# A change to a kernel

A Trainium2 kernel in Tile. Each change is traced through the code before it is run; then its result is given, and at the end why.

## The inputs

From the reference program:

~~~python
D_MODEL = 1024
BATCH = 1
SEQ = 256
DEPTH = 1
MOBA_HEADS = 8
MOBA_HEAD_DIM = 128
MOBA_WIDTH = MOBA_HEADS * MOBA_HEAD_DIM
MOBA_BLOCK = 256
MOBA_TOPK = 3
MOBA_QCHUNK = 32
ROPE_DIM = MOBA_HEAD_DIM // 4
ROPE_THETA = 500000.0
GLA_HEADS = 4
GLA_KEY_DIM = D_MODEL // 2
GLA_VAL_DIM = D_MODEL
GLA_DK = GLA_KEY_DIM // GLA_HEADS
GLA_DV = GLA_VAL_DIM // GLA_HEADS
GLA_GATE_RANK = 16
GLA_GATE_NORMALIZER = 16.0
GLA_CHUNK = 64
N_EXPERTS = 32
TOP_K = 4
D_EXPERT = D_MODEL
SWIGLU_ALPHA = 1.702
SWIGLU_LIMIT = 7.0
EXPERT_ROW_BLOCK = 128
RMS_EPS = 1e-5
N_BRANCHES = 2
IN_SPLITS = (MOBA_WIDTH, MOBA_WIDTH, MOBA_WIDTH, GLA_KEY_DIM, GLA_KEY_DIM, GLA_VAL_DIM, GLA_VAL_DIM, GLA_GATE_RANK, D_MODEL, D_MODEL)
N_IN = 3 * MOBA_WIDTH + 2 * GLA_KEY_DIM + 2 * GLA_VAL_DIM + GLA_GATE_RANK + N_BRANCHES * D_MODEL
kernel_name = "hybrid_moba_gla_moe_adaln_block"
_first_inputs = setup_inputs
_narrow_inputs = setup_inputs
~~~

The reference program's inputs, by name, type and shape:

~~~text
x: float32 [1, 256, 1024]
c: float32 [1, 1024]
w_ada: float32 [1, 1024, 6144]
b_ada: float32 [1, 6144]
norm1_w: float32 [1, 1024]
w_in: float32 [1, 1024, 8208]
gla_gate_w: float32 [1, 16, 512]
gla_gate_b: float32 [1, 512]
gla_norm_w: float32 [1, 256]
w_o_moba: float32 [1, 1024, 1024]
w_o_gla: float32 [1, 1024, 1024]
b_merge: float32 [1, 2048]
w_out: float32 [1, 1024, 1024]
norm2_w: float32 [1, 1024]
w_router: float32 [1, 1024, 32]
b_router: float32 [1, 32]
w_exp_in: float32 [1, 32, 1024, 2048]
b_exp_in: float32 [1, 32, 2048]
w_exp_out: float32 [1, 32, 1024, 1024]
b_exp_out: float32 [1, 32, 1024]
final_norm_w: float32 [1024]
~~~

## The kernel

This version passes the check below. Parts that the changes do not touch are left out, as marked.

~~~python
from contextlib import ExitStack
import numpy as np
import concourse.bass as bass
import concourse.tile as tile
from concourse import mybir
from concourse.bass import ds
from concourse._compat import with_exitstack
F32 = mybir.dt.float32
F32R = mybir.dt.float32r
I32 = mybir.dt.int32
AF = mybir.ActivationFunctionType
OP = mybir.AluOpType
AX = mybir.AxisListType
PSUM = bass.MemoryType.PSUM
T, D = 256, 1024
NH, DH = 8, 128
GH, GDK, GDV = 4, 128, 256
NE, FE = 32, 1024
SL = 64
NR = T // SL - 1
# ... lines 21 to 29 stand in the diff
    0, 1024, 2048, 3072, 3584, 4096, 5120, 6144, 6160, 7184)
K_ID, K_HALF, K_SLOT = 0, 128, 256
K_OH = K_SLOT + T
K_N = K_OH + NE
GLV = (16, 8, 4, 2, 1, 0)
M_CAU, M_TRI, M_GLA = 0, 128, 256
M_COS = M_GLA + 128 * len(GLV)
M_SIN = M_COS + T
M_SEG = M_SIN + T
M_N = M_SEG + 64
NIT = NR * NE
# ... lines 41 to 47 stand in the diff
    g = np.zeros((128, L_N), np.float32)
    p = np.arange(128)
    t[:, K_ID:K_ID + 128] = np.eye(128)
    t[:, K_HALF:K_HALF + 128] = ((p[:, None] // 32) % 2) == (p[None, :] // 64)
    t[:, K_SLOT:K_SLOT + T] = np.arange(T)[None, :] - BIG
    t[:, K_OH:K_OH + NE] = (p[:, None] % 32) == np.arange(NE)[None, :]
    m[:, M_TRI:M_TRI + 128] = p[:, None] < p[None, :]
# ... lines 55 to 67 left out
    m[:, M_SEG] = 0.0
    m[:, M_SEG + 32] = 0.0
    j = np.arange(NIT)
    g[:, L_E:L_E + NIT] = j % NE
    g[:, L_ROW:L_ROW + NIT] = SL * (1 + j // NE)
    g[:, L_IDX] = p + 1.0
    return {"tab": t, "mtab": m, "ltab": g}
# ... lines 75 to 81 stand in the diff
    return {"vec": np.ascontiguousarray(vec.T), "xf": np.ascontiguousarray(xf)}
@with_exitstack
def layer(ctx, tc, a, out, dbg=None):
    nc = tc.nc
    V, S, G, PE = nc.vector, nc.scalar, nc.gpsimd, nc.tensor
    dbg = dbg or {}
    w_ada = a["w_ada"][0]
    w_in, w_exp_in, w_exp_out = a["w_in"][0], a["w_exp_in"][0], a["w_exp_out"][0]
# ... lines 90 to 95 left out
    const = ctx.enter_context(tc.tile_pool(name="const", bufs=1))
    ring = ctx.enter_context(tc.tile_pool(name="ring", bufs=NRING))
    units = ctx.enter_context(tc.tile_pool(name="units", bufs=NU))
    def unit(dt=F32):
        return units.tile([128, 2, T], dt, name="u")
    def flat(u):
        return u.rearrange("p a b -> p (a b)")
    def wtile(view, pool=None):
        wt = (pool or ring).tile([128, 2048], F32, name="w")
        tv = wt.rearrange("p (k n) -> p k n", k=view.shape[1])
        nc.sync.dma_start(tv, view)
        return tv
    def kview(w, c0, c1, k0, k1):
        return w.rearrange("(k p) n -> p k n", p=128)[:, k0:k1, c0:c1]
    vec = const.tile([128, R_N], F32, name="vec")
    S.dma_start(vec, a["vec"])
    kt = const.tile([128, K_N], F32, name="kt")
    ident = kt[:, K_ID:K_ID + 128]
    ones = const.tile([128, 128], F32, name="ones")
    V.memset(ones, 1.0)
    epst = const.tile([128, 1], F32, name="epst")
    V.memset(epst, EPS)
    modT = const.tile([128, 6, 8], F32, name="modT")
    bc = [128, 2, NE]
# ... lines 120 to 122 left out
    items = const.tile([1, 256], I32, name="items")
    nmore = const.tile([1, 1], I32, name="nmore")
    rs2 = const.tile([128, 2], F32, name="rs2")
    h2h, h2l, y = {}, {}, {}
    braw, second = [], []
    with ExitStack() as mx:
        psm = mx.enter_context(tc.tile_pool(name="psm", bufs=1, space=PSUM))
# ... lines 130 to 137 stand in the diff
        spare = ["b", "b", "c", "c", "c"]
        def bank(n):
            return psm.tile([128, 512], F32, name="ps_" + n, bufs={"a": 3, "b": 2, "c": 3}[n])
        def view2(ps):
            return ps.rearrange("p (b t) -> p b t", b=2)
        room = {"lv": 2, "e2": 2, "sc": 2, "rp": 1, "acc": 1}
        def take(n):
# ... lines 145 to 149 left out
        class Bank:
            def __init__(self):
                self.n = spare.pop(0)
                self.t = bank(self.n)
            def free(self):
                spare.append(self.n)
# ... lines 156 to 159 left out
        eng = {"P": 0.0, "V": 0.0, "S": 0.0, "G": 0.0, "D": 0.0}
# ... lines 161 to 171 left out
        def next_load():
            if loads:
                ld = loads.pop(0)
                ld.tv = ld.emit()
                ld.ready = use("D", 3.0, eng["P"] + 2.0)
                seen_.append(ld)
        def queue(emit, uses):
            loads.append(Load(emit, uses))
            return loads[-1]
        def chunk(wmat, c0):
            return [queue(lambda i=i: wtile(kview(wmat, c0, c0 + 512, 4 * i, 4 * i + 4)), 4) for i in range(2)]
        def ada_block(j, i):
            def emit():
                wa = ring.tile([128, 4, 2, 256], F32, name="w")
                for k in range(0, 4, 2):
                    for v in range(2):
                        nc.sync.dma_start(wa[:, k:k + 2, v], kview(w_ada, D * v + 256 * j, D * v + 256 * j + 256,
# ... lines 189 to 191 left out
        def first_block(j, n0, n1):
            def emit():
                wa = ring.tile([128, 2, 2, 512], F32, name="w")
                for n in range(n0, n1):
                    nc.sync.dma_start(wa[:, n - n0],
                                      kview(w_in, C_GQ + 512 * n, C_GQ + 512 * n + 512, 2 * j, 2 * j + 2))
# ... lines 198 to 202 left out
        for j in range(4):
            la.append([ada_block(j, i) for i in range(2)])
            lw.append([first_block(j, 0, 2), first_block(j, 2, 3)])
        l_ada = {v: [] for v in range(2, 6)}
        def ada_loads(v, n):
            for _ in range(n):
                i = len(l_ada[v])
                l_ada[v].append(queue(lambda i=i: wtile(kview(w_ada, D * v, D * v + D, 2 * i, 2 * i + 2)), 2))
        l_gr, l_gb, l_ga, l_qk, l_v, l_og, l_om, l_ow = [], [], [], {}, {}, [], [], []
        l_gv = chunk(w_in, C_GV + 512)
        for v, lst, c0 in ((4, l_gr, C_GR), (3, l_gb, C_GB), (2, l_ga, C_GA)):
            for i in range(2):
                lst.append(chunk(w_in, c0 + 512 * i))
                if v > 2:
                    ada_loads(v, 2)
        for u in range(4):
            for nm, c0 in (("q", C_MQ), ("k", C_MK)):
                l_qk[nm, u] = queue(lambda c=c0 + 256 * u: wtile(kview(w_in, c, c + 256, 0, 8)), 4)
# ... lines 221 to 223 left out
        for lst, w in ((l_og, "w_o_gla"), (l_om, "w_o_moba"), (l_ow, "w_out")):
            lst.extend(chunk(a[w][0], 512 * i) for i in range(2))
        first = [queue(lambda i=i: wtile(kview(w_exp_in[0], 0, 2048, i, i + 1)), 1) for i in range(8)]
        def load_x():
            r = []
            for u in range(4):
                r.append(unit())
# ... lines 231 to 235 left out
        wr = mwork.tile([128, 8, NE], F32, name="wr")
        mt = mwork.tile([128, M_N], F32, name="mt")
        cact = mwork.tile([128, 8], F32, name="cact")
        S.activation(cact, vec[:, R_C:R_C + 8], AF.Sigmoid)
        V.tensor_mul(cact, cact, vec[:, R_C:R_C + 8])
        sx = []
        for u in range(4):
            sx.append(unit())
            S.activation(sx[u], x0[u], AF.Square)
            if u:
                G.tensor_tensor(sx[0], sx[0], sx[u], op=OP.add)
# ... lines 247 to 249 left out
        rst = unit()[:, 0]
        S.activation(rst, pn_.t[:, 0:T], AF.Sqrt, bias=epst, scale=1.0 / D)
        pn_.free()
        rstb = rst[:, None, :].to_broadcast([128, 2, T])
        def split_hi(wv):
            wh = split.tile([128, 2, 256], F32R, name="wh")
            wl = split.tile([128, 2, 256], F32R, name="wl")
            S.copy(wh, wv)
            return wh, wl
        def split_lo(wv, wh, wl, pool_lo):
            (G if pool_lo else V).tensor_tensor(wl, wv, wh.bitcast(F32), op=OP.subtract)
        def quarter(ps, wh, wl, i, ah, al, tokens_out, between=None):
            for b in range(2):
                if b and between:
                    between()
                o = ps[:, 256 * b:256 * b + 256]
                bs = slice(128 * b, 128 * b + 128)
                for kk in range(2):
                    k = 2 * i + kk
                    h_, l_ = ah[i][:, kk], al[i][:, kk]
                    for n, (ww, aa) in enumerate(((wh, h_), (wh, l_), (wl, h_))):
                        lhsT, rhs = (aa[:, bs], ww[:, kk]) if tokens_out else (ww[:, kk, bs], aa)
                        PE.matmul(o, lhsT, rhs, start=(b + k + n == 0), stop=(k == 7 and n == 2),
                                  skip_group_check=True)
        jobs, active, due, ready, want, done_at, pend_ = [], [], [], {}, {}, [], []
        slot_ = {"n": 0}
        def product(wv, ah, al, evac, tokens_out=False, pool_lo=(1, 3)):
            st = {}
            def hi(i):
# ... lines 279 to 281 left out
                pend_.append([use("S", 0.53, max(free, wv(i)[1].ready))])
            def lo(i):
                p = next(p for p in pend_ if len(p) == 1)
                p.append((use("G", 1.25, p[0]) if i in pool_lo else use("V", 0.61, p[0])) + 0.1)
                split_lo(wv(i)[0], *st[i], i in pool_lo)
                wv(i)[1].used()
            def mm(i):
                if i == 0:
                    st["ps"] = bank("a")
                use("P", 0.65, pend_.pop(0)[1])
                quarter(st["ps"], *st[i], i, ah, al, tokens_out, side)
                done_at.append(use("P", 0.65))
                if i == 3:
                    due.append((slot_["n"] + 1, lambda: evac(view2(st["ps"]))))
            for i in range(4):
                jobs.append((lambda i=i: hi(i), lambda i=i: lo(i), lambda i=i: mm(i)))
# ... lines 298 to 302 left out
        def at(f):
            jobs.append((None, None, f))
# ... lines 305 to 349 left out
        hf, hh, hl, xn = [], [], [], []
        acc = {}
        def ada_steps(j, k0, k1):
            for k in range(k0, k1):
                ld = la[j][k // 4]
                w, ck = ld.tv[:, k % 4], cact[:, k:k + 1]
                if k == 0:
                    acc[j] = unit()
                    V.tensor_scalar(acc[j], w, ck, None, op0=OP.mult)
                else:
                    V.scalar_tensor_tensor(acc[j], w, ck, acc[j], op0=OP.mult, op1=OP.add)
                ld.used()
        def norm_unit(j):
            tp = Bank()
            for i in range(4):
                cs = slice(128 * i, 128 * i + 128)
                PE.matmul(tp.t[:, i:i + 1], flat(acc[j])[:, cs], ones[:, 0:1], start=True, stop=True)
            js = slice(2 * j, 2 * j + 2)
            V.tensor_tensor(modT[:, 0:2, js], tp.t[:, 0:4].rearrange("p (v b) -> p v b", v=2),
                            vec[:, R_AD:R_AD + 16].rearrange("p (v k) -> p v k", v=2)[:, :, js], op=OP.add)
# ... lines 370 to 377 stand in the diff
                                op0=OP.mult, op1=OP.add)
                S.activation(hh[j][:, b], xn[j][:, b], AF.Identity, scale=s1[:, k:k + 1], bias=modT[:, 0, k:k + 1])
            V.tensor_tensor(hl[j], hf[j], hh[j].bitcast(F32), op=OP.subtract)
            tap2("hT", j, hf[j])
        gq = gla.tile([128, GH, T], F32, name="gq")
        gk = gla.tile([128, GH, T], F32, name="gk")
        bT = gla.tile([128, GH, T], F32, name="bT")
        ST = late.tile([128, GH, 3, 128], F32, name="ST")
        G.memset(ST, 0.0)
        dseg = ST[:, :, 0::2, :]
        gv, raw, gt, ga = [], [], [], []
        def ev_gv(p):
            gv.append(unit())
            V.tensor_copy(gv[-1], p)
            use("V", 0.62, eng["P"])
        def first_evac(n):
            if n < 4:
                S.activation((gq if n < 2 else gk)[:, 2 * (n % 2):2 * (n % 2) + 2], view2(pb[n]), AF.Copy,
                             scale=GDK ** -0.5 if n < 2 else 1.0)
            else:
                ev_gv(view2(pb[n]))
            if n >= 3:
                spare.append("c")
        def decay():
            room["lv"] -= 2
            glT = unit()
            V.tensor_copy(glT[0:16, 0], gl_bank.t[0:16, 0:T])
            gl_bank.free()
            mn = gla.tile([128, GH, T], F32, name="g4", bufs=2)
            ab = gla.tile([128, GH, T], F32, name="g4", bufs=2)
            yield {"V": 0.35}, "P"
            bks = []
            for h2 in range(2):
                bks.append((yield from take_bank()))
                for h in range(2):
                    hd = 2 * h2 + h
                    PE.matmul(bks[h2].t[:, 256 * h:256 * h + 256], flat(gw)[0:16, 128 * hd:128 * hd + 128],
                              glT[0:16, 0], start=True, stop=True)
            yield {"P": 1.8}, "VS"
            for h2 in range(2):
                for h in range(2):
                    hd = 2 * h2 + h
                    gb = vec[:, R_GB + hd:R_GB + hd + 1]
                    pz = bks[h2].t[:, 256 * h:256 * h + 256]
                    V.tensor_scalar(mn[:, hd], pz, gb, 0.0, op0=OP.add, op1=OP.min)
                    S.activation(ab[:, hd], pz, AF.Abs, bias=gb)
                bks[h2].free()
                yield {"V": 0.7, "S": 0.7}, "VS"
            S.activation(ab, ab, AF.Exp, scale=-1.0)
            yield {"S": 2.3}, "S"
            S.activation(ab, ab, AF.Ln, bias=1.0)
            yield {"S": 2.3}, "G"
            V.tensor_sub(mn, mn, ab)
            yield {"V": 1.1}, "V"
            for h in range(GH):
                V.tensor_tensor_scan(bT[:, h], ones[:, 0:1].to_broadcast([128, T]), mn[:, h], 0.0,
                                     op0=OP.mult, op1=OP.add)
# ... lines 435 to 440 left out
        V.reciprocal(rst, rst)
        ada_steps(0, 6, 8)
        for u in range(4):
            xn.append(unit())
            G.tensor_tensor(xn[u], x0[u], rstb, op=OP.mult)
        gw, wgl = unit(), unit()
        S.dma_start(flat(wgl)[:, 0:128].rearrange("p (k n) -> p k n", k=8), kview(w_in, C_GL, C_GL + 16, 0, 8))
        S.dma_start(flat(gw)[0:16], a["gla_gate_w"][0])
        pb = []
        for n in range(nb_):
            pb.append(bank("a" if n < 3 else "c"))
# ... lines 452 to 456 left out
        for j in range(4):
            if j == 1:
                S.dma_start(mt, a["mtab"])
                S.dma_start(kt, a["tab"])
                S.dma_start(wr, a["w_router"][0].rearrange("(k p) e -> p k e", p=128))
            sp_ = []
            for n in range(nb_ + AHEAD):
                if n < nb_:
                    ld = lw[j][n // 4]
                    wv = ld.tv[:, n // 2 % 2, :, 256 * (n % 2):256 * (n % 2) + 256]
                    sp_.append(split_hi(wv))
# ... lines 468 to 472 left out
                if m_ >= 0:
                    quarter(pb[m_], *sp_[m_], j, hh, hl, blocks[m_][1])
                if m_ == nb_ - 3:
                    for k in range(2 * j, 2 * j + 2):
                        PE.matmul(gl_bank.t[0:16, 0:T], flat(wgl)[:, 16 * k:16 * k + 16], hf[j][:, k % 2],
# ... lines 478 to 485 left out
        for e in eng:
            eng[e] = {"D": -9.0}.get(e, 0.0)
        for ld in seen_:
            ld.ready = 0.0 if ld in sum(lw + la, []) else use("D", 3.0)
        left = {128, 64, 32, 16, 8, 4, 2, 1, 0}
        def level(l):
            ql, qr = gk, gq
            if l:
# ... lines 494 to 497 left out
                qk = gla.tile([128, GH, T], F32, name="g4", bufs=2)
                qv = qk.rearrange("p h (n s l) -> p (h n) s l", s=2, l=l)
                bm = bv[:, :, 0, l - 1:l].to_broadcast([128, nb, l])
                kv = gk.rearrange("p h (n s l) -> p (h n) s l", s=2, l=l)
                qq = gq.rearrange("p h (n s l) -> p (h n) s l", s=2, l=l)
                G.tensor_tensor(qv[:, :, 0, :], bm, bv[:, :, 0, :], op=OP.subtract)
                V.tensor_tensor(qv[:, :, 1, :], bv[:, :, 1, :], bm, op=OP.subtract)
                yield {"V": 0.6, "G": 0.95}, "S"
                S.activation(qk, qk, AF.Exp, scale=1.0 / 16.0)
                yield {"S": 0.95}, "GV"
                G.tensor_tensor(qv[:, :, 0, :], qv[:, :, 0, :], kv[:, :, 0, :], op=OP.mult)
                V.tensor_mul(qv[:, :, 1, :], qv[:, :, 1, :], qq[:, :, 1, :])
                yield {"V": 0.6, "G": 0.95}, "P"
# ... lines 511 to 561 left out
        def gla_out(hp):
# ... lines 563 to 595 left out
            for hh_ in range(2):
# ... lines 597 to 600 left out
                yield {"G": 1.25}, "V" if hh_ == 0 else "S"
            give("e2")
            for hh_ in range(2):
                h = 2 * hp + hh_
                obh[h] = unit(F32R)
                obl[h] = unit(F32R)
                S.copy(obh[h], gv[h])
# ... lines 608 to 610 left out
        def ev_gr(p, u):
            raw.append(unit())
            V.tensor_copy(raw[u], p)
            use("V", 0.62, eng["P"])
        def ev_gate(p, u, col, out_, tl):
            out_.append(tl())
            for b in range(2):
                S.activation(out_[u][:, b], p[:, b], AF.Identity, bias=vec[:, col + 2 * u + b:col + 2 * u + b + 1])
            use("S", 0.66, eng["P"])
        def gates():
            while len(raw) < 4:
                yield {}, ""
            for u in range(4):
# ... lines 624 to 626 left out
                S.activation(sig, raw[u], AF.Sigmoid)
                for b in range(2):
                    V.scalar_tensor_tensor(raw[u][:, b], raw[u][:, b], vec[:, R_GN + b:R_GN + b + 1], sig[:, b],
                                           op0=OP.mult, op1=OP.mult)
# ... lines 631 to 635 left out
            for out_ in (gt, ga):
                for u in range(4):
# ... lines 638 to 640 left out
                    S.activation(out_[u], out_[u], AF.Sigmoid)
                    yield {"S": 0.6}, ""
        def gtile():
            return late.tile([128, 2, T], F32, name="gt", bufs=8)
        def ada_chain(v):
            yield from take("acc")
            acc_ = late.tile([128, D], F32, name="acc")
            for i in range(8):
# ... lines 649 to 653 left out
                if i == 0:
                    V.tensor_scalar(acc_, w, ck, None, op0=OP.mult)
                else:
                    V.scalar_tensor_tensor(acc_, w, ck, acc_, op0=OP.mult, op1=OP.add)
# ... lines 658 to 665 left out
            V.tensor_add(modT[:, v], bk.t[:, 0:8], vec[:, R_AD + 8 * v:R_AD + 8 * v + 8])
# ... lines 667 to 674 left out
        active.append(dec)
        active.append(act_gates)
        active.extend(outs_)
        active.append(ada_run)
        for u in range(2, 4):
            product(half_of(l_gv, u), hh, hl, ev_gv, tokens_out=True, pool_lo=PLO)
        for u in range(4):
            product(half_of(l_gr[u // 2], u), hh, hl, lambda p, u=u: ev_gr(p, u), pool_lo=PLO)
        for u in range(4):
            product(half_of(l_gb[u // 2], u), hh, hl,
                    lambda p, u=u: ev_gate(p, u, R_BM + 8, gt, gtile), pool_lo=PLO)
        for u in range(4):
            product(half_of(l_ga[u // 2], u), hh, hl, lambda p, u=u: ev_gate(p, u, R_BM, ga, gtile))
        cau = mt[:, M_CAU:M_CAU + 128]
        scale = DH ** -0.5
        swap = [(i + 16) % 32 for i in range(32)]
        cosb = mt[0:32, None, M_COS:M_COS + T].to_broadcast([32, 2, T])
        sinb = mt[0:32, None, M_SIN:M_SIN + T].to_broadcast([32, 2, T])
        qkv, oah, oal, heads_, rope_done = {}, {}, {}, [], {}
        def to_attention():
# ... lines 695 to 699 left out
            phase["a"] = phase["p"].enter_context(tc.tile_pool(name="att", bufs=3, side="right"))
        at(to_attention)
        def attn(h):
# ... lines 703 to 713 left out
            s = att.tile([128, 3, 128], F32, name="sc", bufs=2)
            mx8 = att.tile([128, 2], F32, name="mx", bufs=2)
            sm = att.tile([128, 2], F32, name="sm", bufs=2)
            S.copy(s[:, 1], pv[:, 1])
            V.tensor_tensor(s[:, 0::2], pv[:, 0::2], cau[:, None, :].to_broadcast([128, 2, 128]), op=OP.add)
# ... lines 719 to 721 left out
            V.tensor_scalar(mx8, mx8, -scale, None, op0=OP.mult)
            yield {"V": 1.2, "S": 0.3}, "S"
            S.activation(s[:, 0], s[:, 0], AF.Exp, bias=mx8[:, 0:1], scale=scale, accum_out=sm[:, 0:1])
            S.activation(s[:, 1:3], s[:, 1:3], AF.Exp, bias=mx8[:, 1:2], scale=scale, accum_out=sm[:, 1:2])
            yield {"S": 0.75}, "V"
            V.reciprocal(sm, sm)
            V.tensor_scalar(s[:, 0], s[:, 0], sm[:, 0:1], None, op0=OP.mult)
            V.tensor_scalar(s[:, 1:3], s[:, 1:3], sm[:, 1:2], None, op0=OP.mult)
            yield {"V": 0.65}, "P"
            bk = yield from take_bank()
            for i in range(3):
                PE.transpose(bk.t[:, 128 * i:128 * i + 128], s[:, i], ident)
            yield {"P": 0.7}, "S"
            pT = att.tile([128, 3, 128], F32, name="pT", bufs=2)
            S.copy(pT, bk.t[:, 0:384].rearrange("p (s k) -> p s k", s=3))
            bk.free()
            yield {"S": 0.45}, "P"
            bk = yield from take_bank()
            PE.matmul(bk.t[:, 0:T], v_[:, 0, 128 * b:128 * b + 128], pT[:, 0:2], start=True, stop=False)
# ... lines 741 to 748 stand in the diff
            V.tensor_tensor(oal[u][:, b], bk.t[:, 0:T], oah[u][:, b].bitcast(F32), op=OP.subtract)
            bk.free()
            yield {"V": 0.33}, ""
        def ev_rope(p, nm, u):
            att = phase["a"]
            d = att.tile([128, 2, T], F32, name=nm)
            qkv[nm, u] = d
            rope_done[nm, u] = 1e9
            S.copy(d, p)
            copied = use("S", 0.55, eng["P"])
            def rot():
# ... lines 760 to 763 left out
                sw = att.tile([32, 2, T], F32, name="rope", bufs=1)
                V.stream_shuffle(sw, d[0:32], swap)
                V.tensor_mul(d[0:32], d[0:32], cosb)
                yield {"V": 1.2}, "G"
                G.tensor_tensor(sw, sw, sinb, op=OP.mult)
                yield {"G": 1.25}, "V"
# ... lines 770 to 773 left out
        def ev_v(p, u):
            qkv["v", u] = phase["a"].tile([128, 2, T], F32, name="v")
            S.copy(qkv["v", u], p)
            use("S", 0.55, eng["P"])
            for b in range(2):
                heads_.append(attn(2 * u + b))
                active.insert(active.index(ada_run) if ada_run in active else len(active), heads_[-1])
        for u in range(4):
            if u == 3:
                at(lambda: finish(*heads_[0:2]))
            for nm in "qk":
                product(lambda i, ld=l_qk[nm, u]: (ld.tv[:, 2 * i:2 * i + 2], ld), hh, hl, lambda p, nm=nm, u=u: ev_rope(p, nm, u))
            product(half_of(l_v[u // 2], u), hh, hl, lambda p, u=u: ev_v(p, u), tokens_out=True)
        mgh, mgl = [], []
# ... lines 788 to 791 left out
        for u in range(4):
            product(half_of(l_og[u // 2], u), obh, obl, lambda p, u=u: ev_yb(p, u))
        xT = []
        def to_merge():
            finish(*heads_)
            xT.extend(load_x())
        at(to_merge)
# ... lines 799 to 806 stand in the diff
            tap2("mgT", u, gt[u])
        for u in range(4):
            product(half_of(l_om[u // 2], u), oah, oal, lambda p, u=u: ev_ya(p, u))
        s2 = mwork.tile([128, 8], F32, name="s2")
        lbase = mwork.tile([128, NE], F32, name="lbase")
        x1T = xT
        tps, pls = {}, []
        def late_pools():
# ... lines 815 to 817 left out
            phase["r"] = ctx.enter_context(tc.tile_pool(name="ring2", bufs=NR2, side="right"))
            for n in range(2):
                braw.append(unit())
                for i in range(4):
                    c0 = 1024 * (i % 2) + 512 * n
                    nc.sync.dma_start(flat(braw[n])[32 * i:32 * i + 32, :], a["b_exp_in"][0][:, c0:c0 + 512])
            second.extend(wtile(kview(w_exp_in[1], 0, 2048, i, i + 1), phase["r"]) for i in range(NR2))
            V.scalar_tensor_tensor(s2, modT[:, 4], 1.0, vec[:, R_N2:R_N2 + 8], op0=OP.add, op1=OP.mult)
        at(late_pools)
        def base():
            bk = bank("a")
            for k in range(8):
                PE.matmul(bk[:, 0:NE], modT[:, 3, k:k + 1].to_broadcast([128, 128]), wr[:, k],
                          start=(k == 0), stop=False)
            PE.matmul(bk[:, 0:NE], vec[0:NE, R_BR:R_BR + 1].to_broadcast([NE, 128]), ident[0:NE, 0:NE],
                      start=False, stop=True)
            V.tensor_copy(lbase, bk[:, 0:NE])
        def ev_out(p, u):
            if u == 0:
                pls.append(Bank().t)
# ... lines 838 to 843 left out
            for b in range(2):
                k = 2 * u + b
                V.scalar_tensor_tensor(x1T[u][:, b], p[:, b], modT[:, 2, k:k + 1], xT[u][:, b],
                                       op0=OP.mult, op1=OP.add)
                S.activation(sq[:, b], x1T[u][:, b], AF.Square)
                V.tensor_scalar(x2[:, b], x1T[u][:, b], s2[:, k:k + 1], None, op0=OP.mult)
                use("S", 0.33, use("V", 0.7, eng["P"]))
            G.tensor_tensor(sq[:, 0], sq[:, 0], sq[:, 1], op=OP.add)
            def pe():
                for b in range(2):
                    k = 2 * u + b
                    PE.matmul(pl[0:NE, 0:T], wr[:, k], x2[:, b], start=(k == 0), stop=(k == 7), skip_group_check=True)
                PE.matmul(pl[NE:NE + 1, 0:T], ones[:, 0:1], sq[:, 0], start=(u == 0), stop=(u == 3),
                          skip_group_check=True)
                if u == 3:
                    S.copy(lgT, pl[0:NE + 1, 0:T])
                    base()
                for b in range(2):
                    k = 2 * u + b
                    for t in range(2):
                        PE.transpose(tps[t, u // 2][:, 128 * (k % 4):128 * (k % 4) + 128],
                                     x2[:, b, 128 * t:128 * t + 128], ident)
                tap2("x1T", u, x1T[u])
                if u == 1:
                    due.append((slot_["n"] + 2, lambda: (split_tokens(0), split_tokens(1, 0))))
                if u == 2:
                    S.activation(scrap, epst, AF.Sqrt)
            due.append((slot_["n"] + 1, pe))
        lgT = mwork.tile([NE + 1, T], F32, name="lgT")
        scrap = mwork.tile([128, 1], F32, name="scrap")
        def split_tokens(step, kq=0):
            for t in range(2):
                if step == 0:
                    h2h[t, kq], h2l[t, kq] = unit(F32R), unit(F32R)
                    S.copy(flat(h2h[t, kq]), tps[t, kq])
                else:
                    V.tensor_tensor(flat(h2l[t, kq]), tps[t, kq], flat(h2h[t, kq]).bitcast(F32), op=OP.subtract)
        for u in range(4):
            product(half_of(l_ow[u // 2], u), mgh, mgl, lambda p, u=u: ev_out(p, u))
        go()
        while due:
            settle(True)
        rings = [ring] * NRING + [phase["r"]] * NR2
        pre = {0: [ld.tv for ld in first], 1: second}
        pq = bank("a")
        for t in range(2):
            PE.transpose(pq[:, (NE + 1) * t:(NE + 1) * t + NE + 1], lgT[:, 128 * t:128 * t + 128], ident[0:NE + 1, 0:NE + 1])
# ... lines 891 to 904 stand in the diff
            V.scalar_tensor_tensor(lg[:, t], pl[:, t, 0:NE], rs2[:, t:t + 1], lbase,
                                   op0=OP.mult, op1=OP.add)
        tap("lg", lg)
        m8 = mwork.tile([128, 2, 8], F32, name="m8")
        for t in range(2):
            V.max(m8[:, t], lg[:, t])
# ... lines 911 to 914 left out
        thr = m8[:, :, 3:4].to_broadcast(bc)
        V.tensor_tensor(eq, lg, thr, op=OP.is_equal)
        V.tensor_tensor(g_, lg, thr, op=OP.is_gt)
        V.tensor_tensor_scan(inc.rearrange("p t e -> p (t e)"), mt[:, M_SEG:M_SEG + 64],
                             eq.rearrange("p t e -> p (t e)"), 0.0, op0=OP.mult, op1=OP.add)
        V.reduce_sum(ng, g_, axis=AX.X)
        V.tensor_tensor(inc, inc, ng[:, :, None].to_broadcast(bc), op=OP.add)
        V.scalar_tensor_tensor(inc, inc, 4.0, eq, op0=OP.is_le, op1=OP.mult)
        V.tensor_add(msk, g_, inc)
        tri = mt[:, M_TRI:M_TRI + 128]
        pp = bank("a")
        PE.matmul(pp[:, 0:NE], tri, msk[:, 0], start=True, stop=True)
        PE.matmul(pp[:, NE:2 * NE], tri, msk[:, 1], start=True, stop=False)
        PE.matmul(pp[:, NE:2 * NE], ones, msk[:, 0], start=False, stop=True)
        split_tokens(1, 1)
        V.scalar_tensor_tensor(pos, msk, -BIG, pp[:, 0:2 * NE].rearrange("p (t e) -> p t e", t=2),
                               op0=OP.mult, op1=OP.add)
        tap("pos", pos)
        V.tensor_tensor(wts, lg, m8[:, :, 0:1].to_broadcast(bc), op=OP.subtract)
        S.activation(wts, wts, AF.Exp)
        V.tensor_mul(wts, wts, msk)
        V.reduce_sum(ng, wts, axis=AX.X)
        V.reciprocal(ng, ng)
        V.tensor_tensor(wts, wts, ng[:, :, None].to_broadcast(bc), op=OP.mult)
        tap("wts", wts)
# ... lines 940 to 948 stand in the diff
    bx = moe.tile([128, 1024], F32R, name="bx")
    for n in range(2):
        cs = slice(512 * n, 512 * n + 512)
        V.tensor_copy(bx[:, cs], flat(braw[n]))
# ... lines 953 to 1036 stand in the diff
        ph = psh.tile([128, 1024], F32, name="h")
        for b in range(2):
            PE.matmul(ph[:, 512 * b:512 * b + 512], sel, bx[:, 512 * b:512 * b + 512],
                      start=True, stop=False, skip_group_check=True)
        for k in range(8):
            for b in range(2):
                for hf_ in range(2):
                    PE.matmul(ph[64 * hf_:64 * hf_ + 64, 512 * b:512 * b + 512],
# ... lines 1045 to 1066 stand in the diff
                    PE.matmul(po[64 * n:64 * n + 64, :], aT[:, cc, 64 * hf_:64 * hf_ + 64],
                              wo[2 * hf_ + cc // 2][:, cc % 2, 512 * n:512 * n + 512],
                              start=(hf_ + cc == 0), stop=(hf_ == 1 and cc == 3), skip_group_check=True)
        for n in range(2):
            V.tensor_mul(flat(og[n])[64 * par:64 * par + 64], po[64 * n:64 * n + 64],
                         flat(g2[n])[64 * n:64 * n + 64])
# ... lines 1073 to 1081 stand in the diff
        G.dma_start(lv[:, 0:L_N], a["ltab"])
        le, lr = lv[:, L_E:L_E + NIT], lv[:, L_ROW:L_ROW + NIT]
        lx = lv[:, L_IDX:L_IDX + 1]
        val, ord_ = flat(lt[1])[:, 0:NIT], flat(lt[1])[:, NIT:2 * NIT]
        pc = psg.tile([128, 512], F32, name="g")
        for t in range(2):
            PE.matmul(pc[:, 0:NE], ones, msk[:, t], start=(t == 0), stop=(t == 1))
        V.tensor_tensor(val.rearrange("p (r e) -> p r e", e=NE), pc[:, None, 0:NE].to_broadcast([128, NR, NE]),
                        lr.rearrange("p (r e) -> p r e", e=NE), op=OP.is_gt)
        V.tensor_tensor_scan(ord_, ones[:, 0:1].to_broadcast([128, NIT]), val, 0.0, op0=OP.mult, op1=OP.add)
        V.tensor_copy(nmore, ord_[0:1, NIT - 1:NIT])
        V.scalar_tensor_tensor(ord_, ord_, lx, val, op0=OP.is_equal, op1=OP.mult)
        tq = psg.tile([128, 512], F32, name="g")
        for i, l in enumerate((le, lr)):
            itc = moe.tile([128, 1], F32, name="itc", bufs=2)
            V.tensor_tensor(val, ord_, l, op=OP.mult)
# ... lines 1098 to 1124 stand in the diff
        for eng in (nc.sync, V):
            ev[eng] = (eng.value_load(items[0:1, ds(it, 1)], min_val=0, max_val=NE - 1),
                       eng.value_load(items[0:1, ds(it + 128, 1)], min_val=SL, max_val=SL * NR))
        e_s, e_v, r_v = ev[nc.sync][0], ev[V][0], ev[V][1]
        xg, pT = gather(kt[:, ds(r_v + K_SLOT, SL)], ds(e_v, 1), 1)
        wi = load_in(w_exp_in[ds(e_s, 1)].rearrange("o k n -> (o k) n"))
        li = hidden(kt[:, ds(e_v + K_OH, 1)], 0, wi, xg)
# ... lines 1132 to 1152 stand in the diff
    nc = _bacc.Bacc("TRN2", target_bir_lowering=False, num_devices=1)
    arrays, args = {}, {}
    extra = {**constants(), **laid_out(inputs)}
    for name in _INS + list(extra):
        v = extra[name] if name in extra else np.ascontiguousarray(inputs[name])
        arrays[f"in_{name}_dram"] = v
        args[name] = nc.dram_tensor(f"in_{name}_dram", v.shape, mybir.dt.from_np(v.dtype), kind="ExternalInput").ap()
    out = nc.dram_tensor("out_0_dram", (1, T, D), F32, kind="ExternalOutput").ap()
# ... lines 1161 to 1164 left out
~~~

## The check

Each version is built for the chip and then run in the instruction-level simulator with its race detector on. The run must end, and the outputs must be finite and agree with the reference within bounds. A version can fail by a data race, a semaphore race, a deadlock, NaN or inf, wrong values, a read of memory that it has not written, or a refusal by the build. The simulator fills memory that was never written with NaN and refuses most reads of bytes that still belong to an earlier tile. Tile gives a tile its slot at its first write; tiles of one tag take their slots in the order in which the code first writes them, while other ready work may be reordered; a deadlock over slots is found when the kernel is built. The race detector takes semaphore waits and drains, with what follows from them, as order. Queue order serves between TensorE's matmuls and transposes, except in the row-tile case below; on another engine it does not order a compute instruction's write after an earlier compute instruction's read, whatever the distance. It also counts as data races, when nothing orders them, two engines on one PSUM bank and 32-partition quadrant, reads included; two matmuls from different row tiles of one tiling mode into one bank and quadrant; and two Pool instructions in which different Q7 cores both read or both write the same 16 partitions, the cores being counted from each operand's start partition. A wait on an engine's compute instruction covers its earlier compute instructions. Most reads of SBUF or PSUM bytes last written under another tensor's name are refused, padding included.

## Change 1, to the kernel above

~~~diff
--- before.py
+++ after.py
@@ -21,9 +21,9 @@
 EPS = 1e-5
 LIMIT, ALPHA = 7.0, 1.702
 BIG = 1024.0
-NU = 22
+NU, NM = 14, 8
 NRING = 8
-NR2, NR3 = 6, 2
+NR2, NR3 = 6, 5
 NSPLIT = 6
 AHEAD, BACKLOG, PLO = 5, 2.0, (1, 3)
 C_MQ, C_MK, C_MV, C_GQ, C_GK, C_GV, C_GR, C_GL, C_GA, C_GB = (
@@ -41,7 +41,8 @@
 L_E, L_ROW, L_IDX = 0, NIT, 2 * NIT
 L_N = L_IDX + 1
 R_C, R_N1, R_N2, R_BM, R_GB, R_GN, R_BR, R_AD = 0, 8, 16, 24, 40, 44, 46, 47
-R_N = R_AD + 48
+R_FN = R_AD + 48
+R_N = R_FN + 8
 def constants():
     t = np.zeros((128, K_N), np.float32)
     m = np.zeros((128, M_N), np.float32)
@@ -75,7 +76,7 @@
 def laid_out(inputs):
     z = lambda n: np.zeros((1, n), np.float32)
     parts = [np.asarray(inputs[n]).reshape(1, -1) for n in ("c", "norm1_w", "norm2_w", "b_merge", "gla_gate_b",
-                                                           "gla_norm_w", "b_router", "b_ada")]
+                                                           "gla_norm_w", "b_router", "b_ada", "final_norm_w")]
     parts.insert(7, z(128 - NE))
     vec = np.concatenate(parts, axis=1).reshape(R_N, 128)
     xf = np.asarray(inputs["x"]).reshape(T, 8, 128).transpose(2, 1, 0)
@@ -130,8 +131,11 @@
         mx.enter_context(tc.manual_schedule())
         mwork = mx.enter_context(tc.tile_pool(name="mwork", bufs=1))
         split = mx.enter_context(tc.tile_pool(name="split", bufs=NSPLIT))
+        um = mx.enter_context(tc.tile_pool(name="um", bufs=NM))
         tmp = mx.enter_context(tc.tile_pool(name="tmp", bufs=2))
         phase = {"p": ExitStack()}
+        def unit_m():
+            return um.tile([128, 2, T], F32R, name="m")
         lower = ExitStack()
         late = lower.enter_context(tc.tile_pool(name="late", bufs=1, side="right"))
         gla = phase["p"].enter_context(tc.tile_pool(name="gla", bufs=1, side="right"))
@@ -370,8 +374,9 @@
             tp.free()
             V.scalar_tensor_tensor(s1[:, js], modT[:, 1, js], 1.0, vec[:, R_N1 + 2 * j:R_N1 + 2 * j + 2],
                                    op0=OP.add, op1=OP.mult)
-            for lst, dt in ((hf, F32), (hh, F32R), (hl, F32R)):
-                lst.append(unit(dt))
+            hf.append(unit())
+            hh.append(unit_m())
+            hl.append(unit_m())
             for b in range(2):
                 k = 2 * j + b
                 V.tensor_scalar(hf[j][:, b], xn[j][:, b], s1[:, k:k + 1], modT[:, 0, k:k + 1],
@@ -741,8 +746,7 @@
             PE.matmul(bk.t[:, 128:T], v_[:, 1, 128 * b:128 * b + 128], pT[:, 2], start=False, stop=True)
             give("sc")
             if u not in oah:
-                oah[u] = unit(F32R)
-                oal[u] = unit(F32R)
+                oah[u], oal[u] = (unit_m(), unit_m()) if u == 3 else (unit(F32R), unit(F32R))
             yield {"P": 0.7}, "S"
             S.copy(oah[u][:, b], bk.t[:, 0:T])
             yield {"S": 0.33}, "V"
@@ -799,8 +803,8 @@
         def ev_ya(p, u):
             V.tensor_mul(ga[u], p, ga[u])
             V.tensor_add(gt[u], gt[u], ga[u])
-            mgh.append(unit(F32R))
-            mgl.append(unit(F32R))
+            mgh.append(unit_m())
+            mgl.append(unit_m())
             S.copy(mgh[u], gt[u])
             V.tensor_tensor(mgl[u], gt[u], mgh[u].bitcast(F32), op=OP.subtract)
             use("V", 0.62, use("S", 0.55, use("V", 1.2, eng["P"])))
@@ -891,14 +895,6 @@
         pl = pq[:, 0:2 * (NE + 1)].rearrange("p (t e) -> p t e", t=2)
         S.activation(rs2, pl[:, :, NE], AF.Sqrt, bias=epst, scale=1.0 / D)
         split_tokens(0, 1)
-        for t in range(2):
-            for n in range(2):
-                tp = bank("a")
-                for k in range(4):
-                    kk = 4 * n + k
-                    PE.transpose(tp[:, 128 * k:128 * k + 128], x1T[kk // 2][:, kk % 2, 128 * t:128 * t + 128], ident)
-                y[t, n] = unit()
-                S.copy(flat(y[t, n]), tp)
         V.reciprocal(rs2, rs2)
         lg = mwork.tile(bc, F32, name="lg")
         for t in range(2):
@@ -940,9 +936,8 @@
     if "mixer_only" in dbg:
         return
     psh = ctx.enter_context(tc.tile_pool(name="psh", bufs=1, space=PSUM))
-    pso = ctx.enter_context(tc.tile_pool(name="pso", bufs=2, space=PSUM))
     psg = ctx.enter_context(tc.tile_pool(name="psg", bufs=2, space=PSUM))
-    pss = ctx.enter_context(tc.tile_pool(name="pss", bufs=2, space=PSUM))
+    psy = ctx.enter_context(tc.tile_pool(name="psy", bufs=1, space=PSUM))
     moe = ctx.enter_context(tc.tile_pool(name="moe", bufs=1))
     ew = ctx.enter_context(tc.tile_pool(name="ew", bufs=2))
     rings = [ctx.enter_context(tc.tile_pool(name="ring3", bufs=NR3))] * NR3 + rings
@@ -953,84 +948,84 @@
         V.tensor_tensor(bx[64:128, cs], flat(braw[n])[64:128], bx[64:128, cs].bitcast(F32), op=OP.subtract)
     slot = kt[:, K_SLOT:K_SLOT + SL]
     half = kt[:, K_HALF:K_HALF + 128]
-    g2, fw = [], []
+    g2 = []
+    def spread(ps, cols):
+        for k in range(4):
+            PE.matmul(ps[:, 128 * k:128 * k + 128], cols[:, k:k + 1].to_broadcast([128, 128]), ident,
+                      start=True, stop=True)
     def accumulators():
-        bo = [unit(), unit()]
-        wT = ew.tile([NE, T], F32, name="aT")
-        frow = a["final_norm_w"]
+        for t in range(2):
+            for n in range(2):
+                y[t, n] = psy.tile([128, 512], F32, name=f"y{t}{n}")
+                for k in range(4):
+                    kk = 4 * n + k
+                    PE.matmul(y[t, n][:, 128 * k:128 * k + 128], x1T[kk // 2][:, kk % 2, 128 * t:128 * t + 128],
+                              ident, start=(k == 0), stop=True, skip_group_check=True)
+        wT = ew.tile([NE, T], F32, name="aT", bufs=1)
         tp = psg.tile([128, 512], F32, name="g")
         for t in range(2):
             PE.transpose(tp[0:NE, 128 * t:128 * t + 128], wts[:, t], ident)
         V.tensor_copy(wT, tp[0:NE, 0:T])
         for n in range(2):
-            G.dma_start(flat(bo[n])[0:NE], a["b_exp_out"][0][:, 512 * n:512 * n + 512])
-            fw.append(unit())
-            G.dma_start(flat(fw[n]), bass.AP(tensor=frow.tensor, offset=frow.offset + 512 * n, ap=[[0, 128], [1, 512]]))
+            bo = flat(unit())[0:NE]
+            G.dma_start(bo, a["b_exp_out"][0][:, 512 * n:512 * n + 512])
             ps = psg.tile([128, 512], F32, name="g")
-            for k in range(4):
-                PE.matmul(ps[:, 128 * k:128 * k + 128], modT[:, 5, 4 * n + k:4 * n + k + 1].to_broadcast([128, 128]),
-                          ident, start=True, stop=True)
+            spread(ps, modT[:, 5, 4 * n:4 * n + 4])
             g2.append(unit())
             S.copy(flat(g2[n]), ps)
-        for t in range(2):
-            for n in range(2):
-                ps = pss.tile([128, 512], F32, name="s")
-                wb = unit()
-                PE.matmul(ps, wT[:, 128 * t:128 * t + 128], flat(bo[n])[0:NE], start=True, stop=True)
-                V.tensor_mul(flat(wb), ps, flat(g2[n]))
-                V.tensor_add(y[t, n], y[t, n], wb)
+            V.tensor_mul(bo, bo, flat(g2[n])[0:NE])
+            for t in range(2):
+                PE.matmul(y[t, n], wT[:, 128 * t:128 * t + 128], bo, start=False, stop=True, skip_group_check=True)
     def gather(slots, es, ne):
-        P = unit(F32R).rearrange("p t (e s) -> p t e s", e=4)[:, :, 0:ne]
-        pw = unit().rearrange("p t (e s) -> p t e s", e=4)[:, :, 0:ne]
+        P = ew.tile([128, 2, 2, SL], F32R, name="P", bufs=1)[:, :, 0:ne]
+        pw = ew.tile([128, 2, 2, SL], F32, name="pw", bufs=1)[:, :, 0:ne]
         shp = [128, ne, SL]
         for t in range(2):
             V.tensor_tensor(P[:, t], slots[:, None, :].to_broadcast(shp),
                             pos[:, t, es][:, :, None].to_broadcast(shp), op=OP.is_equal)
-        xg = ew.tile([128, 8, 4 * SL], F32, name="xg", bufs=1)
+        xg = ew.tile([128, 8, 2 * SL], F32, name="xg", bufs=1)
         w_ = ne * SL
         pr = psg.tile([128, 512], F32, name="g")
         for t in range(2):
             PE.matmul(pr[:, 0:w_], rs2[:, t:t + 1].to_broadcast([128, 128]), P[:, t].bitcast(F32),
                       start=(t == 0), stop=(t == 1))
-        rr = ew.tile([128, 4 * SL], F32, name="rr", bufs=1)
+        rr = ew.tile([128, 2 * SL], F32, name="rr", bufs=1)
         S.copy(rr[:, 0:w_], pr[:, 0:w_])
-        for k2 in range(4):
+        for q in range(2):
             ps = psg.tile([128, 512], F32, name="g")
-            for kk in range(2):
-                k = 2 * k2 + kk
-                o = ps[:, 256 * kk:256 * kk + w_]
+            for kk in range(4):
+                o = ps[:, 128 * kk:128 * kk + w_]
                 n = 0
                 for hx in (h2h, h2l):
                     for t in range(2):
-                        PE.matmul(o, flat(hx[t, k // 4])[:, 128 * (k % 4):128 * (k % 4) + 128], P[:, t],
+                        PE.matmul(o, flat(hx[t, q])[:, 128 * kk:128 * kk + 128], P[:, t],
                                   start=(n == 0), stop=(n == 3))
                         n += 1
-            xk = xg[:, 2 * k2:2 * k2 + 2, 0:w_]
-            V.tensor_tensor(xk, ps.rearrange("p (b s) -> p b s", b=2)[:, :, 0:w_],
-                            rr[:, None, 0:w_].to_broadcast([128, 2, w_]), op=OP.mult)
-            for kk in range(2):
-                k = 2 * k2 + kk
+            V.tensor_tensor(xg[:, 4 * q:4 * q + 4, 0:w_], ps.rearrange("p (b s) -> p b s", b=4)[:, :, 0:w_],
+                            rr[:, None, 0:w_].to_broadcast([128, 4, w_]), op=OP.mult)
+            for k in range(4 * q, 4 * q + 4):
                 S.activation(xg[:, k, 0:w_], xg[:, k, 0:w_], AF.Identity, bias=modT[:, 3, k:k + 1])
         for t in range(2):
             V.tensor_tensor(pw[:, t], P[:, t].bitcast(F32),
                             wts[:, t, es][:, :, None].to_broadcast(shp), op=OP.mult)
-        pT = []
-        step = min(2, ne)
-        for h in range(0, ne, step):
-            ps = psg.tile([128, 512], F32, name="g")
-            for t in range(2):
-                PE.transpose(ps[0:step * SL, 128 * t:128 * t + 128], pw[:, t, h:h + step, :], ident)
-            q = ew.tile([128, T], F32, name="pT", bufs=4)
-            S.copy(q[0:step * SL], ps[0:step * SL, 0:T])
-            pT.append(q)
+        ps = psg.tile([128, 512], F32, name="g")
+        for t in range(2):
+            PE.transpose(ps[0:w_, 128 * t:128 * t + 128], pw[:, t], ident)
+        pT = ew.tile([128, T], F32, name="pT")
+        S.copy(pT[0:w_], ps[0:w_, 0:T])
         return xg, pT
     def next_ring():
         rings.append(rings.pop(0))
         return rings[-1]
     def load_in(w, got=[]):
         return got + [wtile(kview(w, 0, 2048, i, i + 1), next_ring()) for i in range(len(got), 8)]
-    def load_out(w):
-        return [wtile(kview(w, 0, 1024, 2 * i, 2 * i + 2), next_ring()) for i in range(4)]
+    def load_out(w, fine=False):
+        r = [wtile(kview(w, 0, 1024, 2 * i, 2 * i + 2), next_ring()) for i in range(4 - fine)]
+        if fine:
+            r.append(next_ring().tile([128, 2, 1024], F32, name="w"))
+            for k in range(2):
+                nc.sync.dma_start(r[3][:, k:k + 1], kview(w, 0, 1024, 6 + k, 7 + k))
+        return r
     def hidden(onehot, i, wi, xg):
         sel = ew.tile([128, 128], F32R, name="sel")
         V.tensor_tensor(sel, half, onehot.to_broadcast([128, 128]), op=OP.mult)
@@ -1045,22 +1040,21 @@
                               xg[:, k, SL * i:SL * i + SL],
                               wi[k][:, 0, 1024 * hf_ + 512 * b:1024 * hf_ + 512 * b + 512],
                               start=False, stop=(k == 7), skip_group_check=True)
-        gl = ew.tile([128, 512], F32, name="gl", bufs=1)
         li = ew.tile([128, 512], F32, name="li")
         sg_ = ew.tile([128, 512], F32, name="sg", bufs=1)
-        V.tensor_scalar(gl, ph[:, 0::2], LIMIT, None, op0=OP.min)
-        S.activation(sg_, gl, AF.Sigmoid, scale=ALPHA)
+        V.tensor_scalar(sg_, ph[:, 0::2], LIMIT, None, op0=OP.min)
+        S.activation(sg_, sg_, AF.Sigmoid, scale=ALPHA)
         V.tensor_scalar(li, ph[:, 1::2], LIMIT, -LIMIT, op0=OP.min, op1=OP.max)
-        V.scalar_tensor_tensor(li, li, 1.0, gl, op0=OP.add, op1=OP.mult)
-        V.tensor_mul(li, li, sg_)
+        V.scalar_tensor_tensor(li, li, 1.0, sg_, op0=OP.add, op1=OP.mult)
+        V.scalar_tensor_tensor(li, ph[:, 0::2], LIMIT, li, op0=OP.min, op1=OP.mult)
         return li
     def output(li, wo, og, par):
         ps = psg.tile([128, 512], F32, name="g")
         for cc in range(4):
             PE.transpose(ps[:, 128 * cc:128 * cc + 128], li[:, 128 * cc:128 * cc + 128], ident)
-        aT = ew.tile([128, 4, 128], F32, name="aT")
+        aT = ew.tile([128, 4, 128], F32, name="aT", bufs=1)
         S.copy(aT, ps.rearrange("p (c s) -> p c s", c=4))
-        po = pso.tile([128, 512], F32, name="o")
+        po = psg.tile([128, 512], F32, name="g")
         for hf_ in range(2):
             for cc in range(4):
                 for n in range(2):
@@ -1073,9 +1067,8 @@
     def scatter(og, pT, rows=128):
         for t in range(2):
             for n in range(2):
-                ps = pss.tile([128, 512], F32, name="s")
-                PE.matmul(ps, pT[0:rows, 128 * t:128 * t + 128], flat(og[n])[0:rows], start=True, stop=True)
-                V.tensor_add(flat(y[t, n]), flat(y[t, n]), ps)
+                PE.matmul(y[t, n], pT[0:rows, 128 * t:128 * t + 128], flat(og[n])[0:rows], start=False, stop=True,
+                          skip_group_check=True)
     def further_rounds():
         lt = [unit(), unit()]
         lv = flat(lt[0])
@@ -1098,27 +1091,52 @@
             V.reduce_sum(itc, val, axis=AX.X)
             PE.transpose(tq[0:1, 128 * i:128 * i + 128], itc, ident)
             V.tensor_copy(items[:, 128 * i:128 * i + 128], tq[0:1, 128 * i:128 * i + 128])
+    fs = moe.tile([128, 2, 2], F32, name="fs")
+    fr = moe.tile([128, 2], F32, name="fr")
+    def final_weights():
+        ps = psh.tile([128, 1024], F32, name="h")
+        for n in range(2):
+            spread(ps[:, 512 * n:512 * n + 512], vec[:, R_FN + 4 * n:R_FN + 4 * n + 4])
+        r = []
+        for n in range(2):
+            r.append(unit())
+            S.copy(flat(r[n]), ps[:, 512 * n:512 * n + 512])
+        return r
+    def final(fw):
+        for t in range(2):
+            o = [unit(), unit()]
+            for n in range(2):
+                S.activation(flat(o[n]), y[t, n], AF.Square, accum_out=fs[:, t, n:n + 1])
+            V.tensor_tensor(fr[:, t:t + 1], fs[:, t, 0:1], fs[:, t, 1:2], op=OP.add)
+            S.activation(fr[:, t:t + 1], fr[:, t:t + 1], AF.Sqrt, bias=epst, scale=1.0 / D)
+            V.reciprocal(fr[:, t:t + 1], fr[:, t:t + 1])
+            for n in range(2):
+                V.scalar_tensor_tensor(flat(o[n]), y[t, n], fr[:, t:t + 1], flat(fw[n]), op0=OP.mult, op1=OP.mult)
+                nc.sync.dma_start(out[0, 128 * t:128 * t + 128, 512 * n:512 * n + 512], flat(o[n]))
     pend, gs, og = None, {}, None
     n_exp = dbg.get("n_exp", NE)
     for e in range(n_exp + 1):
         if e < n_exp:
-            if e % 4 == 0:
-                gs[e // 4] = gather(slot, slice(e, e + 4), 4)
+            if e % 2 == 0:
+                gs[e // 2] = gather(slot, slice(e, e + 2), 2)
             wi = load_in(w_exp_in[e], pre.get(e, []))
-            li = hidden(kt[:, K_OH + e:K_OH + e + 1], e % 4, wi, gs[e // 4][0])
+            li = hidden(kt[:, K_OH + e:K_OH + e + 1], e % 2, wi, gs[e // 2][0])
         if e == 0:
             accumulators()
         if e > 0:
             pe_ = e - 1
-            wo = load_out(w_exp_out[pe_])
+            wo = load_out(w_exp_out[pe_], pe_ == NE - 1)
+            if pe_ == NE - 1:
+                fw = final_weights()
             if pe_ % 2 == 0:
                 og = [unit(), unit()]
             output(pend, wo, og, pe_ % 2)
             if pe_ % 2 == 1:
-                scatter(og, gs[pe_ // 4][1][(pe_ // 2) % 2])
+                scatter(og, gs[pe_ // 2][1])
         if e == 2:
             further_rounds()
         pend = li
+    final(fw)
     more = nc.values_load(nmore, min_val=0, max_val=NR * NE)
     with tc.For_i(0, more, 1) as it:
         ev = {}
@@ -1132,21 +1150,10 @@
         wo = load_out(w_exp_out[ds(e_s, 1)].rearrange("o k n -> (o k) n"))
         og = [unit(), unit()]
         output(li, wo, og, 0)
-        scatter(og, pT[0], SL)
-    fs = moe.tile([128, 2, 2], F32, name="fs")
-    fr = moe.tile([128, 2], F32, name="fr")
-    for t in range(2):
-        for n in range(2):
-            jk = unit()
-            S.activation(jk, y[t, n], AF.Square, accum_out=fs[:, t, n:n + 1])
-        V.tensor_tensor(fr[:, t:t + 1], fs[:, t, 0:1], fs[:, t, 1:2], op=OP.add)
-        S.activation(fr[:, t:t + 1], fr[:, t:t + 1], AF.Sqrt, bias=epst, scale=1.0 / D)
-        V.reciprocal(fr[:, t:t + 1], fr[:, t:t + 1])
-        for n in range(2):
-            V.scalar_tensor_tensor(y[t, n], y[t, n], fr[:, t:t + 1], fw[n], op0=OP.mult, op1=OP.mult)
-            nc.sync.dma_start(out[0, 128 * t:128 * t + 128, 512 * n:512 * n + 512], flat(y[t, n]))
+        scatter(og, pT, SL)
+        final(final_weights())
 _INS = ['w_ada', 'w_in', 'gla_gate_w', 'w_o_moba', 'w_o_gla', 'w_out', 'w_router', 'w_exp_in', 'b_exp_in',
-        'w_exp_out', 'b_exp_out', 'final_norm_w']
+        'w_exp_out', 'b_exp_out']
 def kernel(**inputs):
     import concourse.bacc as _bacc
     from concourse.bass_utils import run_bass_kernel_spmd as _run
~~~

### Trace

1. Hunks in order.
 - Constants: `NU` 22 to 14, new `NM = 8`, `NR3` 2 to 5. `vec` gains columns `R_FN`, 8 wide.
 - `laid_out`: `final_norm_w` is appended.
 - New pool `um`, tag "m". `hh`, `hl`, `oah[3]`, `oal[3]`, `mgh`, `mgl` move to it.
 - The SBUF `y` block is removed. `pso` and `pss` are removed and `psy` (four names) is added.
 - `accumulators`: `y` is built in PSUM by identity matmuls, and the output bias is added by matmul.
 - `gather` handles two experts. `P` and `pw` are in `ew`; `xg`, `rr`, `pT` shrink.
 - `load_out` has a fine last tile; `hidden` drops `gl`; `output` puts `po` under tag "g"; `scatter` accumulates in `y`.
 - `final_weights` and `final` are new, called before the dynamic loop and inside it. `_INS` drops one name.

2. `vec` layout. `b_router` is part 6, the zeros go in at 7, `b_ada` starts at column 47 and ends at 95, so the appended 1024 values are columns 95 to 102. `R_FN = 47 + 48 = 95` and `R_N = 103` match, and the reshape has 103*128 values. In `spread`, output column j of block k is `sum_p cols[p,k]*ident[p,j] = cols[j,k]`, on every output partition. That is feature 128k+j, the order `final` needs. No printed line still reads `a["final_norm_w"]`.

3. PSUM banks after the mixer: `psh` 2, `psg` 2, `psy` four names of one bank each, 4. The total is 8 of 8. Tag "g" peaks at two: `ps` and `po` in `output`, `pc` and `tq` in `further_rounds`, `tp` then `ps` in `accumulators`. In `output`, `ps` is finished by `S.copy(aT, ...)` before `po` is read. No third live tile is required.

4. Accumulation bits of `y`. Does a clear destroy a partial sum? For k=0, `start=True` clears the bank's bits and writes columns 0 to 127. For k=1..3, `start=False` finds clear bits and overwrites, as the Trainium skill's PSUM page states. All 512 columns then have set bits over all quadrants. The bias matmul and every scatter use `start=False` and add. No other start matmul names a `psy` bank. Row tiles: operands start at partition 0 with K = 128, 32 or 64, so no two different row tiles of one mode meet in a bank. TensorE order serves for the rest.

5. Values of the bias term. Before: `(wT.T @ bo) * g2`. Now `bo *= g2[0:NE]`, and `g2` is the same on every partition, so `wT.T @ (bo*g2)` is equal. `bo` is DMA-written on 32 partitions and only those are read. Both inputs start in quadrant 0.

6. Slots of `um`. The four `hh` and four `hl` take 8. All are read until the last `v` product. `attn(6)` is created in `ev_v` for u=3, after those matmuls, so `oah[3]` and `oal[3]` find free slots. During the `l_om` products, evacuations u=0,1,2 take 6 more, total 8. Does u=3 block? Its evacuation is queued at `if i == 3` of the product's own `mm`, after the last reads of `oah[3]` and `oal[3]`, so these two are released by matmuls earlier in order. `mgh[3]`, `mgl[3]` take them. There is no cycle.

7. Slots of `units`, 14. While `hh`/`hl` lived in the old 22, all else had 14; the new split keeps that. Early: `x0` 4 and `sx` 4, with `rst` and `acc` about 10. After `hh` is released: `obh`/`obl` 8 plus `oah`/`oal` for u=0..2, 6, makes 14. At `to_merge` the eight are released by the `l_og` matmuls before `load_x` takes 4: 10. With `braw`, 12. Later `x1T` 4, `braw` 2, `h2h`/`h2l` 8: exactly 14, since `y` no longer takes any. Whether `gv` and `raw` are all gone when `oah[2]` is first written depends on the omitted body of `to_attention`; `sq` and `x2` are omitted too. Nothing printed exceeds 14.

8. `units` in the expert phase. `bx` releases `braw`, and the `y` matmuls release `x1T`. Then `h2*` 8, `g2` 2, and `og` 2 plus `fw` 2 at e=32 make 14. In `final`, `og` has gone after scatter; the first `o` pair makes 14, and the second pair waits for the output DMAs and reads of the first. In the loop: 8 + 2 + `og` 2 + weights 2, then `o` after `og`. It fits.

9. `gather`. At ne=2, `w_`=128 and four blocks fill 512 columns; at ne=1 only the first 64 of each block are written and read. Each four-matmul group ends before the next start, so cleared bits do no harm. `pT` has two slots: pair k's is read at e=2k+2 after gather k+1 is written, and gather k+2 comes later. `xg` with one slot is last read by e=2k+1. Rows 64*(e%2) agree with `og` parity and `gs[pe_ // 2]`.

10. `hidden`. `sg_` holds min, then its sigmoid; `li` = (clamp+1)*sigmoid; then min(gate, LIMIT)*`li`. This is the same product, with one PSUM tensor input per Vector instruction.

11. Rings. 5+8+6 = 19 slots; an expert needs 12. The fine tile has the same 8 KiB, `4 - True` = 3, and both k halves are DMA-written before `wo[3]` is read.

12. Space. Mixer: 14+8 = 22 units as before, `vec` about +32 bytes. Expert phase: `units` -16 KiB, `ring3` +24, `xg` -4, `rr` -0.5, `pT` -2, `gl` -2, `aT` -2, `P` and `pw` +2: net -0.5 KiB.

13. `final`. The Square output and the later Vector write on `o` are ordered by Tile's tracking. `y` is read in PSUM by ScalarE and VectorE, one input each. If the loop runs, scatter adds to `y` and `final` rewrites `out`; each back edge is a drain and barrier. `fr` is recomputed from fresh `fs`.

14. Weighing. The riskiest new access is accumulation into the long-lived `y` banks, closed by `start=(k == 0)` and `start=False` everywhere after. The remaining doubt is an exactly full `units` pool around omitted lines, which would be a deadlock at build. The printed counts fit, so the forecast is a pass.

Verdict before the run: it passes the check (chance of passing: 77 in 100).

### Result

The version passed the check.

## Why change 1 passed

A near version deadlocked:

~~~text
DeadlockException: Deadlock detected!
Tile u_3245 (needed by I-3262, InstTensorCopy from kernel.py::752) is waiting for a slot of tag 'u' (without tag= or offset=, a tile's tag is its name) of pool 'units' (bufs=14); all of that tag's slots are held by u_1915, u_1916, u_1957, u_1958, u_1972, u_1973, u_2012, u_2013, u_2427, u_2428, u_2711, u_2712, u_2971, u_2972.
Tile w_3347 (needed by I-3348, InstDMACopy from kernel.py::107) is waiting for a slot of tag 'w' (without tag= or offset=, a tile's tag is its name) of pool 'ring' (bufs=8); all of that tag's slots are held by w_2661, w_2716, w_2845, w_2950, w_3005, w_3046, w_3179, w_3225.
[cut]
~~~

From that version to this one:

~~~diff
--- before.py
+++ after.py
@@ -747,6 +747,5 @@
             give("sc")
             if u not in oah:
-                oah[u] = unit(F32R)
-                oal[u] = unit(F32R)
+                oah[u], oal[u] = (unit_m(), unit_m()) if u == 3 else (unit(F32R), unit(F32R))
             yield {"P": 0.7}, "S"
             S.copy(oah[u][:, b], bk.t[:, 0:T])
@@ -961,6 +960,6 @@
                 for k in range(4):
                     kk = 4 * n + k
-                    PE.transpose(y[t, n][:, 128 * k:128 * k + 128], x1T[kk // 2][:, kk % 2, 128 * t:128 * t + 128],
-                                 ident)
+                    PE.matmul(y[t, n][:, 128 * k:128 * k + 128], x1T[kk // 2][:, kk % 2, 128 * t:128 * t + 128],
+                              ident, start=(k == 0), stop=True, skip_group_check=True)
         wT = ew.tile([NE, T], F32, name="aT", bufs=1)
         tp = psg.tile([128, 512], F32, name="g")
~~~

The place most likely to break was the slot supply for the last pair of attention outputs. `units` has 14 slots. `obh`/`obl` for four heads take 8, and `oah`/`oal` for u = 0, 1, 2 take 6, so the pool is full.

The `obh`/`obl` slots come free only with the `l_og` matmuls. The code queues these after the last `ev_v`, which is what makes head 6 active. If the first write to `oah[3]` is issued before those matmuls, it waits for slots that only later work can free.

The near version allotted every pair with `unit(F32R)` and deadlocked in the build. Its message names u_3245, needed by an InstTensorCopy at the line of `S.copy(oah[u][:, b], bk.t[:, 0:T])`. The 14 holders are seven consecutive pairs, likely four `obh`/`obl` and three `oah`/`oal`. The blocked w_3347 in `ring` likely follows from it.

In this version `(unit_m(), unit_m()) if u == 3` draws on `um`. Its 8 slots held `hh` and `hl`, last read by the final `v` product, before `ev_v` creates head 6. `mgh`/`mgl` then take the other 6. Their last pair reuses the slots of `oah[3]`/`oal[3]`, whose last reads come before that evacuation.

The rule is that a slot is taken at first write, in code order within a tag. It comes from the check's text, and the message shows it at work.

On a chip. No chip run of this version is shown, and a pass in the simulator leaves that open.

The trace in hindsight. The forecast was right. Steps 6 and 7 decided it: `um` has free slots when `oah[3]` is written, and `units` stands at 8 + 6 = 14, the count that the near version's message shows as full. Step 6 did not say that a fifteenth tile in `units` would deadlock.

Step 7 has one false count: "With braw, 12". `at(late_pools)` follows all the `l_om` products, which hold the last reads of `oah[0]` to `oah[2]`, so the printed tiles are `xT` 4 plus `braw` 2, that is 6.

Step 7 rested on left-out lines (`to_attention`, `sq`, `x2`). The clean build settles that `units` suffices there. The passing run settles the doubt over the `y` sums of step 4 for the simulator only.

To carry over. When a change splits a full tile pool in two, count for each new first write which tiles hold the slots, and, where none is free, check that the last reads of one of them do not depend on that write or on work queued behind it.
